# Modulated transformer stack: sparse attention, FFN, gated MLP and latent attention

A Trainium2 kernel in Tile, and a series of changes to it. Each change is traced through the code, then its result is given.

The kernel keeps a 256-token residual `X` on chip, transposed as sixteen blocks of 128 features, and runs an attention layer, an FFN, a gated MLP and a latent-attention layer over it. Weights arrive by DMA in `raw` tiles and are split into `wh` and `wl`; activations are split the same way into `act` tiles, and TensorE adds three products per pair into a PSUM bank. Modulation vectors come from `mod_part` (a multiply and reduce on VectorE) and `mod_cols` (matmuls); for all but `sc1` and `sh1`, the generator `mod_rest` drives both between weight blocks. Tiles rotate through tagged slots, such as `SLOTS` for tag `ab` and `NRAW` for tag `raw`. The dependencies tracked per tile order the engines, while the places where generators are resumed fix the order in which the code writes its instructions.

## The inputs

The reference program's inputs, by name, type and shape:

~~~text
x: float32 [1, 256, 2048]
c: float32 [1, 2048]
w_mod: float32 [1, 2048, 12288]
b_mod: float32 [1, 12288]
norm_attn: float32 [1, 2048]
w_in: float32 [1, 2048, 3664]
attn_sinks: float32 [1, 16]
kv_norm: float32 [1, 256]
w_uk: float32 [1, 16, 256, 64]
w_uv: float32 [1, 16, 256, 64]
rel_bias: float32 [32, 32]
w_out: float32 [1, 2048, 2048]
norm_ffn: float32 [1, 2048]
w_up: float32 [1, 2048, 11264]
conv_w: float32 [1, 3, 5632]
conv_b: float32 [1, 5632]
w_down: float32 [1, 5632, 2048]
norm_final: float32 [2048]
c_2: float32 [1, 2048]
ada_w_2: float32 [2, 2048, 6144]
ada_b_2: float32 [2, 6144]
norm_g_2: float32 [2, 2048]
a_w_in_2: float32 [1, 2048, 12288]
a_ln_g_2: float32 [1, 4096]
a_ln_b_2: float32 [1, 4096]
a_w_s_2: float32 [1, 16, 128, 128]
a_b_s_2: float32 [1, 16, 128]
a_w_out_2: float32 [1, 4096, 2048]
kv_ada_w_2: float32 [2048, 4096]
kv_ada_b_2: float32 [4096]
kv_norm_g_2: float32 [2048]
kv_w_dkv_2: float32 [2048, 576]
kv_g_kva_2: float32 [512]
kv_w_ukv_2: float32 [512, 4096]
kv_g_kn_2: float32 [128]
kv_g_kr_2: float32 [64]
b_w_in_2: float32 [1, 2048, 2560]
b_g_qa_2: float32 [1, 512]
b_w_uq_2: float32 [1, 512, 3072]
b_g_qn_2: float32 [1, 128]
b_g_qr_2: float32 [1, 64]
b_w_out_2: float32 [1, 2048, 2048]
~~~

## The kernel

This version passes the check below. Parts that the changes do not touch are left out, as marked.

~~~python
import math
from contextlib import ExitStack
import numpy as np
import concourse.bacc as bacc
import concourse.bass as bass
import concourse.tile as tile
from concourse import mybir
from concourse.bass_utils import run_bass_kernel_spmd
F32 = mybir.dt.float32
F32R = mybir.dt.float32r
BF16 = mybir.dt.bfloat16
I32 = mybir.dt.int32
AF = mybir.ActivationFunctionType
OP = mybir.AluOpType
AX = mybir.AxisListType
PSUM = bass.MemoryType.PSUM
DRAM = bass.MemoryType.DRAM
P = 128
T = 256
D = 2048
DB = D // P
FF = 5632
GW = 4096
EPS = 1e-6
NEG = -1e30
LOW = -3e38
QF = 11
QG = 8
SLOT = 520
LO = SLOT - T
SLOTS = 36
BUFS = {"t": 9, "pT": 5, "s": 3}
NRAW, NW = 5, 5
WOB = (0, 2)
NPRE, NMID, NF, NG = 3, 2, 6, 5
RP, RWA, RWB, RF, RG, RM = 1.8, 1.25, 1.25, 0.82, 0.5, 0.6
WA = 1024 + 256 + 128 + 128 + 80
LATE = (0, 200, 200)
PAIRS = [(j, 8 + j) for j in range(8)]
COLS = ["sc1", "g1"]
MODS = ["sc1", "sh1", "g1", "sc2", "sh2", "g2", "shA", "scA", "gA", "kvsh", "kvsc", "shB", "scB", "gB"]
def _blocks(w):
    k, n = w.shape
    return w.reshape(k // P, P, n // P, P).transpose(2, 1, 0, 3)
def _cols(v):
    return v.reshape(-1, P).T
def _layout(a):
    c = np.ascontiguousarray
    m = {}
    x = a["x"][0]
    m["xT"] = c(x.reshape(T, DB, P).transpose(2, 1, 0))
    wm, wa, wk = a["w_mod"][0], a["ada_w_2"], a["kv_ada_w_2"]
    bm, ba, bk = a["b_mod"][0], a["ada_b_2"], a["kv_ada_b_2"]
    def col(w, j):
        return w[..., j * D:(j + 1) * D]
    def at(m_, a_, k_):
        return {"sh1": col(m_, 0), "sc1": col(m_, 1), "g1": col(m_, 2), "sh2": col(m_, 3),
                "sc2": col(m_, 4), "g2": col(m_, 5), "shA": col(a_[0], 0), "scA": col(a_[0], 1),
                "gA": col(a_[0], 2), "kvsh": col(k_, 0), "kvsc": col(k_, 1), "shB": col(a_[1], 0),
                "scB": col(a_[1], 1), "gB": col(a_[1], 2)}
# ... lines 61 to 66 left out
    def vec(name, v):
        nonlocal at_
        v = _cols(v)
        off[name] = at_
        at_ += v.shape[1]
        parts.append(v)
# ... lines 73 to 131 left out
def _constants():
# ... lines 133 to 158 left out
    k["cosT"] = np.tile(cos.T, (4, 1))
    k["sinT"] = np.tile(sin.T, (4, 1))
    k["cs"] = np.concatenate([cos.reshape(2, P, 32), sin.reshape(2, P, 32)], 2).transpose(1, 0, 2).reshape(P, 128)
    return {n_: np.ascontiguousarray(v) for n_, v in k.items()}
def _turned(ap):
    return _two(ap)[:, :, ::-1]
def _two(ap):
    return ap.rearrange("p (a b) -> p a b", a=2)
class Build:
    def __init__(self, ctx, nc, tc, ap, off, out):
        self.ctx, self.nc, self.tc, self.ap, self.off, self.out = ctx, nc, tc, ap, off, out
        pool = lambda name, **kw: ctx.enter_context(tc.tile_pool(name=name, **kw))
# ... lines 171 to 180 left out
    def bank(self):
        return self.ps.tile([P, 512], F32, name="bank", tag="bank")
    def tmp(self, tag="t", shape=(P, T), dt=F32, bufs=None):
        return self.tp.tile(list(shape), dt, name=tag, tag=tag, bufs=BUFS.get(tag, bufs))
    def act(self):
        return self.ab.tile([P, SLOT], F32R, name="act", tag="ab")
    def pair(self):
        return self.ab.tile([P, 2, T], F32, name="pair", tag="ab")
    def vec(self, name, j=0, n=1):
        o = self.off[name] + j
        return self.vecs[:, o:o + n]
    def load_const(self, name):
        src = self.ap[name]
        t = self.con.tile(list(src.shape), F32, name="k_" + name)
        self.nc.sync.dma_start(t, src)
        return t
    def evac(self, out, in_, scale=1.0, which=None):
        if which is None:
            self.flip ^= 1
            which = self.flip
        if which:
            self.nc.scalar.activation(out, in_, AF.Copy, scale=scale)
        elif scale == 1.0:
            self.nc.vector.tensor_copy(out, in_)
        else:
            self.nc.vector.tensor_scalar(out, in_, scale, None, op0=OP.mult)
    def split(self, src, turned=False):
        ab = self.act()
        hi, lo = ab[:, :T], ab[:, LO:]
# ... lines 210 to 213 left out
        return ab
    def rsqrt(self, ss, n, scale, more=None):
        nc = self.nc
        x = self.tmp("rs_x", (P, n))
        if more is None:
            nc.vector.tensor_scalar(x, ss, scale, EPS, op0=OP.mult, op1=OP.add)
        else:
            nc.vector.scalar_tensor_tensor(x, ss, scale, more, op0=OP.mult, op1=OP.add)
        h = self.tmp("rs_h", (P, n), I32)
        nc.vector.tensor_scalar(h, x.bitcast(I32), 1, None, op0=OP.arith_shift_right)
        y = self.tmp("rs_i", (P, n), I32)
        nc.vector.tensor_scalar(y, h, -1.0, float(0x5F3759DF), op0=OP.mult, op1=OP.add)
        y = y.bitcast(F32)
        for it in range(3):
            a = self.tmp("rs_a", (P, n))
            nc.vector.scalar_tensor_tensor(a, y, -0.5, x, op0=OP.mult, op1=OP.mult)
            b = self.tmp("rs_b", (P, n))
            nc.vector.tensor_mul(b, a, y)
            z = self.tmp("rs_y", (P, n), bufs=4)
            nc.vector.scalar_tensor_tensor(z, b, 1.5, y, op0=OP.add, op1=OP.mult)
            y = z
        return y
    def diagonal(self, r):
        diag = self.tmp("t", (P, 2, P))
        for tb in range(2):
            self.chain = self.nc.vector.tensor_scalar(diag[:, tb], self.ident, r[:, tb:tb + 1], None, op0=OP.mult).ins
        return diag
    def row(self, diag):
        ps = self.bank()
        self.nc.tensor.matmul(ps[:, :T], self.ones, diag.rearrange("p a b -> p (a b)"), start=True, stop=True)
        out = self.tmp("row", (P, T), bufs=2)
        self.nc.scalar.copy(out, ps[:, :T])
        return out
    def token_sums(self, acc, n=P):
        ps = self.bank()
        for tb in range(2):
            self.nc.tensor.matmul(ps[:, tb:tb + 1], acc[:n, tb * P:(tb + 1) * P], self.ones[:n, :1],
                                  start=True, stop=True)
        return ps[:, :2]
    def add_square(self, acc, src, first, scale=1.0):
        if first:
            self.nc.scalar.activation(acc, src, AF.Square, scale=scale)
        else:
            sq = self.tmp()[:src.shape[0]]
            self.nc.scalar.activation(sq, src, AF.Square, scale=scale)
            self.nc.vector.tensor_add(acc, acc, sq)
    def load(self, src, n=2048):
        raw = self.wp.tile([P, 2048], F32, name="raw", tag="raw", bufs=NRAW)
        self.nc.sync.dma_start(raw[:, :n], src)
        return raw
    def parts(self, raw, lo, hi):
        nc, n = self.nc, hi - lo
        h = self.wp.tile([P, 1024], F32R, name="wh", tag="wh", bufs=NW)
        l = self.wp.tile([P, 1024], F32R, name="wl", tag="wl", bufs=NW)
        nc.scalar.activation(h[:, :n], raw[:, lo:hi], AF.Copy)
        nc.vector.tensor_sub(l[:, :n], raw[:, lo:hi], h[:, :n].bitcast(F32))
        return h, l
    def product(self, ps, hl, xs, first=True, last=True, width=P, ext=0):
        mm = self.nc.tensor.matmul
        h, l = hl
        n = T + ext
        for k, x in enumerate(xs):
            s = slice(k * width, (k + 1) * width)
            mm(ps[:, :n], h[:, s], x[:, :n], start=first and k == 0, stop=False)
            mm(ps[:, :T], h[:, s], x[:, LO:], start=False, stop=False)
            mm(ps[:, :n], l[:, s], x[:, :n], start=False, stop=last and k == len(xs) - 1)
    def weights(self, src, kt, rate):
        raw = self.load(src, kt * P)
        hl = [self.parts(raw, k * P, min(k + 8, kt) * P) for k in range(0, kt, 8)]
        self.step(rate)
        return hl
    def multiplied(self, hl, xs, ext=0):
        ps = self.bank()
        for i, part in enumerate(hl):
            self.product(ps, part, xs[8 * i:8 * i + 8], i == 0, i == len(hl) - 1, ext=ext)
        return ps
    def block(self, src, xs, rate, ext=0):
        return self.multiplied(self.weights(src, len(xs), rate), xs, ext)
    def opening(self, src, n, sums, roots, rest):
        w = [self.weights(src(i), DB, 0) for i in range(NPRE)]
        out = [self.multiplied(w[0], self.xg, 2)]
        diag = self.diagonal(roots(sums()))
        out += [self.multiplied(w[i], self.xg, 2) for i in range(1, NMID)]
        R = self.row(diag)
        out += [self.multiplied(w[i], self.xg, 2) for i in range(NMID, NPRE)]
        with self.tc.issue_after(self.chain):
            rest(0, R)
            for i in range(NPRE, n):
                out.append(self.block(src(i), self.xg, 0, 2))
                rest(i - 2, R)
        return out, R
    def half_blocks(self, src, xs, rate, whole=None, between=None):
        raw = self.load(src)
        out = []
        for e in range(2):
            ps = self.bank()
            if whole is None:
                self.product(ps, self.parts(raw, e * 1024, e * 1024 + 1024), xs)
            else:
                for k, x in enumerate(whole):
                    self.nc.tensor.matmul(ps[:, :T], raw[:, e * 1024 + k * P:e * 1024 + k * P + P], x,
                                          start=k == 0, stop=k == 7)
            out.append(ps[:, :T])
# ... lines 317 to 320 left out
    def token_product(self, banks, hl, xs, width, k0, kt):
        mm = self.nc.tensor.matmul
        h, l = hl
        for kk, x in enumerate(xs):
            s = slice(kk * width, (kk + 1) * width)
            k = k0 + kk
            for tb in range(2):
                xh, xl = x[:, tb * P:(tb + 1) * P], x[:, LO + tb * P:LO + (tb + 1) * P]
                ps = banks[tb][:, :width]
                mm(ps, xh, h[:, s], start=k == 0, stop=False)
                mm(ps, xh, l[:, s], start=False, stop=False)
                mm(ps, xl, h[:, s], start=False, stop=k == kt - 1)
    def token_block(self, srcs, xs, width, rate):
        banks = [self.bank(), self.bank()]
        k = 0
        for src in srcs:
            raw = self.load(src, 4 * width)
            for j in range(2):
                hl = self.parts(raw, j * 2 * width, (j + 1) * 2 * width)
                self.token_product(banks, hl, xs[k:k + 2], width, k, len(xs))
                k += 2
            self.step(rate)
        return banks
    def mod_tile(self, name):
        if name not in self.mod:
            self.mod[name] = [self.con.tile([P, DB], F32, name="m_" + name), 0]
        return self.mod[name][0]
    def condition(self, src):
        if self.c_src == src:
            return
        self.c_src = src
        self.c_all = self.wp.tile([P, D], F32, name="c_all", tag="c_all", bufs=1)
        if src == "c_row":
            self.nc.sync.dma_start(self.c_all[:1], self.ap[src])
            for q in range(4):
                s = slice(q * 512, q * 512 + 512)
                ps = self.bank()
                self.nc.tensor.matmul(ps, self.ones[:1], self.c_all[:1, s], start=True, stop=True)
                self.nc.scalar.activation(self.c_all[:, s], ps, AF.Silu)
        else:
            self.nc.sync.dma_start(self.c_all, self.ap[src].to_broadcast((P, D)))
            self.nc.scalar.activation(self.c_all, self.c_all, AF.Silu)
    def mod_part(self, name, j):
        i = MODS.index(name)
        self.condition("c_row" if i < 6 else "c2_row")
        raw = self.wp.tile([P, D], F32, name="mraw", tag="raw", bufs=NRAW)
        self.nc.sync.dma_start(raw, self.ap["wmods"][i, j])
        out = self.mod_tile(name)
        with self.tc.high_priority(offset=-self.late):
            self.nc.vector.tensor_tensor_reduce(out=raw, in0=raw, in1=self.c_all, scale=1.0,
                                                scalar=self.vec("b_" + name, j), op0=OP.mult, op1=OP.add,
                                                accum_out=out[:, j:j + 1])
        self.mod[name][1] += 1
    def mod_cols(self, name, q):
        nc = self.nc
        bank = self.bank()
        for i in range(2):
            raw = self.load(self.ap["w_cols"][COLS.index(name), q, i])
            for e in range(8):
                r = 32 * (e % 4)
                nc.tensor.matmul(bank[r:r + 32, :T], self.cact[:, 8 * i + e], raw[:, e * T:e * T + T],
                                 start=i == 0 and e < 4, stop=i == 1 and e >= 4)
            if i == 0:
                yield
        line = self.tmp()
        nc.scalar.copy(line, bank[:, :T])
        ps = self.bank()
        for b in range(2):
            nc.tensor.matmul(ps[:, b:b + 1], line[:, b * P:(b + 1) * P], self.ones[:, :1], start=True, stop=True)
        s = slice(2 * q, 2 * q + 2)
        nc.vector.tensor_add(self.mod_tile(name)[:, s], ps[:, :2], self.vec("b_" + name, 2 * q, 2))
        self.mod[name][1] += 2
        yield
    def mod_rest(self):
        for name in MODS[2:]:
            if name in COLS:
                for q in range(8):
                    if q % 2:
                        yield from self.mod_cols(name, q)
                    else:
                        for j in (2 * q, 2 * q + 1):
                            self.mod_part(name, j)
                            yield
            else:
                for j in range(DB):
                    self.mod_part(name, j)
                    yield
    def step(self, rate):
        self.credit += rate
        while self.credit >= 1.0:
            self.credit -= 1.0
            next(self.bg, None)
    def need(self, name):
        while name not in self.mod or self.mod[name][1] < DB:
            next(self.bg)
        return self.mod[name][0]
    def gain(self, g, sc, name):
        out = self.con.tile([P, sc.shape[1]], F32, name=name)
        self.nc.vector.scalar_tensor_tensor(out, sc, 1.0, g, op0=OP.add, op1=OP.mult)
        return out
    def modulated(self, R, gain, shift, blocks, whole=None):
        xs = []
        for a in blocks:
            t = self.tmp()
            self.nc.vector.tensor_mul(t, self.X[:, a], R)
            if whole is None:
                f = self.tmp()
            else:
                if a % 2 == 0:
                    two = self.pair()
                f = two[:, a % 2]
                whole.append(f)
            self.nc.scalar.activation(f, t, AF.Identity, bias=shift[:, a:a + 1], scale=gain[:, a:a + 1])
            xs.append(self.split(f))
        return xs
# ... lines 436 to 456 left out
    def norm_root(self, blocks, feats):
        acc = self.tmp("nacc", bufs=1)
        for i, b in enumerate(blocks):
            self.add_square(acc[:b.shape[0]], b, i == 0)
        return self.rsqrt(self.token_sums(acc, blocks[0].shape[0]), 2, 1.0 / feats)
    def normed(self, blocks, root, gain):
        R = self.row(self.diagonal(root))
        xs = []
        for i, b in enumerate(blocks):
            f = self.tmp()
            self.nc.vector.scalar_tensor_tensor(f, b, gain[:, i:i + 1], R, op0=OP.mult, op1=OP.mult)
            xs.append(self.split(f))
        return xs
    def residual(self, b, ps, gate):
        self.nc.vector.scalar_tensor_tensor(self.X[:, b], ps[:, :T], gate[:, b:b + 1], self.X[:, b],
                                            op0=OP.mult, op1=OP.add)
# ... lines 473 to 493 left out
    def values(self, ps, pT, v0, v1):
        mm = self.nc.tensor.matmul
        mm(ps[:, :T], v0, pT[:, :T], start=True, stop=False)
        mm(ps[:, P:T], v1, pT[:, T:3 * P], start=False, stop=True)
    def attend(self, heads, q, kk, vv, h0, step, mask, sinks, whole):
# ... lines 499 to 513 left out
        for r in range(2):
            for i, (o, n) in enumerate(((0, P), (P, T))):
                nc.scalar.activation(s[:, r, o:o + n], s[:, r, o:o + n], AF.Exp, bias=nm[:, r, i:i + 1],
                                     scale=1.0, accum_out=sums[:, r, i:i + 1])
        if sinks is not None:
            es = self.tmp("a_es", (P, 2, 2))
            for r in range(2):
                nc.scalar.activation(es[:, r], nm[:, r], AF.Exp, bias=sinks[:, heads[r]:heads[r] + 1], scale=1.0)
            t = self.tmp("a_t", (P, 2, 2))
            nc.vector.tensor_add(t, sums, es)
# ... lines 524 to 526 left out
        for r in range(2):
            for i, (o, n) in enumerate(((0, P), (P, T))):
                nc.scalar.activation(s[:, r, o:o + n], s[:, r, o:o + n], AF.Copy, scale=rec[:, r, i:i + 1])
        yield
        pTs = [self.transposed(s[:, r]) for r in range(2)]
        yield
        ps_o = self.bank()
        mm = nc.tensor.matmul
        for r in range(2):
            mm(ps_o[r * 64:r * 64 + 64, :T], vv(r, 0), pTs[r][:, :T], start=True, stop=False)
        for r in range(2):
            mm(ps_o[r * 64:r * 64 + 64, P:T], vv(r, 1), pTs[r][:, T:3 * P], start=False, stop=True)
        if whole is not None:
            self.nc.scalar.copy(_turned(whole), _two(ps_o[:, :T]))
        yield self.split(ps_o[:, :T], turned=True)
    def setup(self):
        nc = self.nc
        self.vecs = self.load_const("vecs")
        self.ones = self.con.tile([P, P], F32, name="ones")
        nc.vector.memset(self.ones, 1.0)
        self.cact = self.con.tile([P, DB, 32], F32, name="cact")
        nc.vector.memset(self.cact, 0.0)
        nc.scalar.activation(self.cact[:, :, 0], self.vec("c", 0, DB), AF.Silu)
        self.c_src = None
        self.X = self.con.tile([P, DB, T], F32, name="X")
        self.acc = self.con.tile([P, T], F32, name="ssacc")
        self.condition("c_row")
        a = self.mod_cols("sc1", 0)
        nc.sync.dma_start(self.X, self.ap["xT"])
        self.ident = self.load_const("ident")
        for q in range(2):
            next(a)
            self.mod_part("sh1", q)
        for k in range(DB):
            self.add_square(self.acc, self.X[:, k], k == 0)
        self.R = self.row(self.diagonal(self.rsqrt(self.token_sums(self.acc), 2, 1.0 / D)))
        self.bg = self.mod_rest()
        self.identb = self.con.tile([P, P], BF16, name="identb")
        nc.vector.tensor_copy(self.identb, self.ident)
    def tables(self, pool):
        nc = self.nc
        self.causal = pool.tile([P, 384], F32, name="causal")
        nc.sync.dma_start(self.causal, self.ap["causal"])
        self.sinks = pool.tile([P, 16], F32, name="sinks")
        nc.sync.dma_start(self.sinks, self.ap["sinks"].to_broadcast((P, 16)))
        onehot, bneg, rel = (self.tmp("pT", (32, n)) for n in (384, 384, 32))
        for t, n in ((onehot, "onehot"), (bneg, "bneg"), (rel, "rel_bias")):
            nc.sync.dma_start(t, self.ap[n])
        ps = self.bank()
        nc.tensor.matmul(ps[:32, :384], rel, onehot, start=True, stop=True)
        bt = self.tmp("pT", (32, 384))
        nc.vector.tensor_add(bt, ps[:32, :384], bneg)
        self.bias = self.dr.tile([32, 384], F32, name="bias")
        nc.sync.dma_start(self.bias, bt)
    def first_attention(self):
        nc, ap = self.nc, self.ap
        with self.tc.tile_pool(name="pa", bufs=1, reuse_waits="tile") as pool:
            isc = 64 ** -0.5 * 16 ** -0.5
            rate = RP
            gain = self.con.tile([P, DB], F32, name="gg1")
            xs = []
            def modulated(blocks):
                s = slice(blocks[0], blocks[-1] + 1)
                nc.vector.scalar_tensor_tensor(gain[:, s], self.mod_tile("sc1")[:, s], 1.0,
                                               self.vec("norm_attn", blocks[0], len(blocks)), op0=OP.add, op1=OP.mult)
                xs.extend(self.modulated(self.R, gain, self.mod_tile("sh1"), blocks))
            sums = [self.bank() for _ in range(7)]
            def tile_of(k):
                raw = self.load(ap["w_a"][k], WA)
                x = xs[k]
                hl = [self.parts(raw, 0, 1024), self.parts(raw, 1024, WA)]
                for i in (12, *range(12)):
                    h, l = hl[i // 8]
                    n = 80 if i == 12 else P
                    s = slice(i % 8 * P, i % 8 * P + n)
                    ps = sums[i // 2][:n, i % 2 * T:i % 2 * T + T]
                    mm = nc.tensor.matmul
                    mm(ps, h[:, s], x[:, :T], start=k == 0 and i % 2 == 0, stop=False)
                    mm(ps, h[:, s], x[:, LO:], start=False, stop=False)
                    mm(ps, l[:, s], x[:, :T], start=False, stop=k == DB - 1 and (i % 2 == 1 or i == 12))
            modulated(range(2))
            for q in range(8):
                if q < 7:
                    a = self.mod_cols("sc1", q + 1)
                    next(a)
                    self.mod_part("sh1", 2 * q + 2)
                tile_of(2 * q)
                if q < 7:
                    next(a)
                    self.mod_part("sh1", 2 * q + 3)
                    modulated(range(2 * q + 2, 2 * q + 4))
                tile_of(2 * q + 1)
                if q == 5:
                    self.tables(pool)
            keys = self.pair()
            kiT = keys[:, 0]
            ps = sums[6]
            nc.scalar.copy(kiT[:64], ps[:64, :T])
            nc.scalar.copy(kiT[64:], ps[:64, :T])
            wiT = self.tmp("t", (16, T))
            nc.scalar.activation(_turned(wiT), _two(ps[64:80, :T]), AF.Copy, scale=isc)
            def taken(i, turned):
                out = self.pair()
                o, ps = out.rearrange("p e t -> p (e t)"), sums[i]
                if turned:
                    o, ps = (z.rearrange("p (a b) -> p a b", a=4) for z in (o, ps))
                    o = o[:, :, ::-1]
                nc.scalar.copy(o, ps)
                return out
            qis = [taken(i, True) for i in range(4)]
            kv = taken(5, False)
            ckv = taken(4, False)
            ps = self.bank()
            wi = pool.tile([P, 2, 16], F32, name="wi")
            for tb in range(2):
# ... lines 642 to 644 left out
            def query(n, between=None):
                if n % 2 == 0:
                    q_pairs.append(self.pair())
                ps = self.bank()
                hl = self.weights(ap["w_q"][n], DB, rate)
                self.product(ps, hl[0], xs[:8], True, False)
                if between is not None:
                    between()
                self.product(ps, hl[1], xs[8:], False, True)
                nc.scalar.activation(_turned(q_pairs[n // 2][:, n % 2]), _two(ps[:, :T]), AF.Copy, scale=0.125)
            idx = pool.tile([P, 384], F32, name="idx")
# ... lines 656 to 665 left out
            va = pool.tile([P, 2, P], F32, name="va")
# ... lines 667 to 670 left out
            work = [idx, pool.tile([P, 384], F32, name="idx2")]
# ... lines 672 to 680 left out
            def whole(j):
                if j % 2 == 0:
                    two = self.pair()
                    pairs.extend((two[:, 0], two[:, 1]))
                return pairs[len(pairs) - 2 + j % 2]
# ... lines 686 to 696 left out
            def values():
                raw = self.load(ap["w_uv"])
                hl = [self.parts(raw, k * 1024, k * 1024 + 1024) for k in range(2)]
                vh.extend(self.pair() for _ in range(4))
                for cb in range(2):
                    s = slice(cb * 512, cb * 512 + 512)
                    banks = [self.bank(), self.bank()]
                    for k in range(2):
                        self.token_product(banks, [x[:, s] for x in hl[k]], cs[k:k + 1], 512, k, 2)
                    for tb in range(2):
                        for e in range(2):
                            self.evac(vh[2 * cb + e][:, tb], banks[tb][:, e * T:e * T + T], which=1)
# ... lines 709 to 719 left out
            for n in range(16):
# ... lines 721 to 733 left out
                if n == 8:
                    pen = work[1]
                    nc.vector.tensor_scalar(pen, idx, LOW / 2, NEG, op0=OP.is_gt, op1=OP.mult)
                    penb = pool.tile([P, 384], BF16, name="penb")
# ... lines 738 to 764 left out
    def ffn(self):
# ... lines 766 to 798 left out
        for q in range(4):
            g2 = self.need("g2")
            if q == 3:
                gA = self.gain(self.vec("nA", 0, DB), self.need("scA"), "ggA0")
                gg = self.con.tile([P, DB], F32, name="ggA")
# ... lines 804 to 813 left out
    def gmlp(self):
# ... lines 815 to 817 left out
        with self.tc.tile_pool(name="pg", bufs=1, reuse_waits="tile") as pool:
# ... lines 819 to 821 left out
            def roots(sums):
                s1e = self.tmp("g_s", (P, 2), bufs=1)
                nc.vector.tensor_scalar(s1e, sums[0], EPS / D, EPS * EPS, op0=OP.mult, op1=OP.add)
                return self.rsqrt(sums[1], 2, 1.0 / D, s1e)
            def sums():
                both.extend((self.token_sums(self.acc), self.token_sums(self.acc2)))
                return both
# ... lines 829 to 835 left out
            def gelu_u(q, e, hl=None):
                pu = self.multiplied(hl or self.weights(ap["w_u"][q * QG + e], DB, rate), xs)
                nc.scalar.activation(um[q][e // 2][:, e % 2], pu[:, :T], AF.Gelu_apprx_tanh)
            v = {}
            st = pool.tile([P, 2, 8, 6], F32, name="st")
            for cg in range(8):
                banks = self.token_block([ap["w_v"][cg, kc] for kc in range(4)], xs, 512, rate)
                for tb in range(2):
                    v[tb, cg] = self.ab.tile([P, 512], F32, name="v", tag="ab")
# ... lines 845 to 851 left out
            ag = pool.tile([P, 2, 2], F32, name="ag")
# ... lines 853 to 865 left out
            def gates(q):
                n = QG // 2
                wst = pool.tile([P, n, P], F32, name="wst", tag="wst", bufs=2)
# ... lines 869 to 871 left out
                bs = pool.tile([P, n, P], F32, name="bs", tag="bs")
# ... lines 873 to 898 left out
            for q in range(4):
# ... lines 900 to 915 left out
                for b2 in range(8):
                    for e, ps in enumerate(self.half_blocks(ap["w_ao"][q, b2], ys, 0 if q == 3 else rate)):
                        b = 2 * b2 + e
                        self.residual(b, ps, gA)
                        if q == 3:
                            xg.append(self.scaled(b, gg))
                            self.add_square(self.acc, self.X[:, b], b == 0)
            self.xg = xg
    def head_roots(self, src, n, width):
        nc = self.nc
        ss = self.tmp("hn_s", (P, 2, n))
        for tb in range(2):
            sq = self.ab.tile([P, n * width], F32, name="sq", tag="ab")
            nc.scalar.activation(sq, src(tb), AF.Square)
            nc.vector.tensor_reduce(ss[:, tb], sq.rearrange("p (a b) -> p a b", a=n), axis=AX.X, op=OP.add)
        return self.rsqrt(ss.rearrange("p a b -> p (a b)"), 2 * n, 1.0 / width)
    def mla(self):
        nc, ap = self.nc, self.ap
        mm = nc.tensor.matmul
        rate = RM
        with self.tc.tile_pool(name="pm", bufs=1, reuse_waits="tile") as pool:
            kvsh = self.need("kvsh")
            self.shifts(self.xg, kvsh)
            shB = self.need("shB")
            gB = self.gain(self.vec("nB", 0, DB), self.need("scB"), "ggB")
            xs = []
            first, R = self.opening(lambda i: ap["w_dkv"][i], 5, lambda: self.token_sums(self.acc),
                                    lambda ss: self.rsqrt(ss, 2, 1.0 / D),
                                    lambda i, R: xs.extend(self.modulated(R, gB, shB, range(8 * i, min(DB, 8 * i + 8)))))
            two = [self.pair(), self.pair()]
            raw_c = [two[i // 2][:, i % 2] for i in range(4)]
            for i in range(4):
                self.finish(raw_c[i], first[i], R, AF.Identity)
            kr = self.pair()[:, 0]
            self.finish(kr, first[4], R, AF.Identity)
            two = [self.pair(), self.pair()]
            raw_q = [two[i // 2][:, i % 2] for i in range(4)]
            for i in range(4):
                self.evac(raw_q[i], self.block(ap["w_bin"][i], xs, rate)[:, :T])
                if i == 0:
                    root_c = self.norm_root(raw_c, 512)
                if i == 1:
                    ck = self.normed(raw_c, root_c, self.vec("kva", 0, 4))
                if i == 2:
                    root_k = self.norm_root([kr[:64]], 64)
            zs = {}
            def gate(i):
                if i % 2 == 0:
                    zs[i // 2] = self.pair()
                ps = self.block(ap["w_bin"][4 + i], xs, rate)
                nc.scalar.activation(zs[i // 2][:, i % 2], ps[:, :T], AF.Silu)
            def fill(n):
                for _ in range(n):
                    next(more, None)
            def gates():
                for i in range(16):
                    gate(i)
                    yield
            more = gates()
            fill(1)
            root_q = self.norm_root(raw_q, 512)
            Rk = self.row(self.diagonal(root_k))
            fill(1)
            trib = pool.tile([P, P], BF16, name="trib")
            tri = self.tmp("t", (P, P))
            nc.sync.dma_start(tri, ap["tri"])
            nc.vector.tensor_copy(trib, tri)
            kn = self.tmp()
            nc.vector.scalar_tensor_tensor(kn, kr, self.vec("gkr"), Rk, op0=OP.mult, op1=OP.mult)
            rot, cosT, sinT = (self.tmp("t", (P, n)) for n in (P, T, T))
            for t, n in ((rot, "rot"), (cosT, "cosT"), (sinT, "sinT")):
                nc.sync.dma_start(t, ap[n])
            ps = self.bank()
            mm(ps[:, :T], rot, kn, start=True, stop=True)
            t1 = self.tmp()
            nc.vector.tensor_mul(t1, ps[:, :T], sinT)
            nc.vector.tensor_mul(kn, kn, cosT)
            krT = pool.tile([P, T], F32, name="krT")
            nc.vector.tensor_add(krT, t1, kn)
            cq = self.normed(raw_q, root_q, self.vec("gqa", 0, 4))
            cs = self.tmp("t", (P, 2, 64))
            nc.sync.dma_start(cs.rearrange("p a b -> p (a b)"), ap["cs"])
            g = self.tmp("t", (P, 64))
            nc.sync.dma_start(g, ap["g_qr"].to_broadcast((P, 64)))
            rc = pool.tile([P, 2, 64], F32, name="rc")
            rsn = pool.tile([P, 2, 64], F32, name="rsn")
            for tb in range(2):
                for s in range(2):
                    nc.vector.tensor_mul(rc[:, tb, s * 32:s * 32 + 32], cs[:, tb, :32], g[:, s * 32:s * 32 + 32])
                nc.vector.scalar_tensor_tensor(rsn[:, tb, :32], cs[:, tb, 32:], -1.0, g[:, 32:], op0=OP.mult, op1=OP.mult)
                nc.vector.tensor_mul(rsn[:, tb, 32:], cs[:, tb, 32:], g[:, :32])
            def keys(c4):
                banks = self.token_block([ap["w_ukv"][c4]], ck, 512, rate)
                rn = self.head_roots(lambda tb: banks[tb], 4, P)
                kk = self.wp.tile([P, 2, 4, P], F32, name="kk", tag="c_all", bufs=1)
                for tb in range(2):
                    nc.vector.tensor_mul(kk[:, tb], banks[tb].rearrange("p (a b) -> p a b", a=4),
                                         rn[:, tb * 4:tb * 4 + 4].unsqueeze(2).to_broadcast([P, 4, P]))
                yield
                kT = [self.pair(), self.pair()]
                for tb in range(2):
                    ps = self.bank()
                    for h in range(4):
                        nc.tensor.transpose(ps[:, h * P:(h + 1) * P], kk[:, tb, h], self.ident)
                    for half in range(2):
                        nc.scalar.activation(kT[half][:, :, tb * P:(tb + 1) * P], _two(ps[:, half * T:half * T + T]),
                                             AF.Copy, scale=self.vec("gkn"))
                yield kT
            def values(c4):
                banks = self.token_block([ap["w_ukv"][4 + c4]], ck, 512, rate)
                vv = [self.pair(), self.pair()]
                for tb in range(2):
                    for half in range(2):
                        self.evac(vv[half][:, tb], banks[tb][:, half * T:half * T + T])
                return vv
            scale = (128 + 64) ** -0.5
            def queries(g):
                banks = self.token_block([ap["w_uq"][g]], cq, 384, rate)
                rn = self.head_roots(lambda tb: banks[tb][:, :T], 2, P)
                rr = self.head_roots(lambda tb: banks[tb][:, T:384], 2, 64)
                both = []
                for tb in range(2):
                    qn = self.tmp("pT", (P, 384))
                    both.append(qn)
                    nc.vector.tensor_mul(_two(qn[:, :T]), _two(banks[tb][:, :T]),
                                         rn[:, tb * 2:tb * 2 + 2].unsqueeze(2).to_broadcast([P, 2, P]))
                    x = self.tmp("t", (P, 2, 64))
                    nc.vector.tensor_mul(x, _two(banks[tb][:, T:384]),
                                         rr[:, tb * 2:tb * 2 + 2].unsqueeze(2).to_broadcast([P, 2, 64]))
                    ro = _two(qn[:, T:384])
                    nc.vector.tensor_mul(ro, x, rc[:, tb].unsqueeze(1).to_broadcast([P, 2, 64]))
                    y = self.tmp("t", (P, 2, 64))
                    for s in range(2):
                        nc.vector.tensor_mul(y[:, :, s * 32:s * 32 + 32], x[:, :, 32 - s * 32:64 - s * 32],
                                             rsn[:, tb, s * 32:s * 32 + 32].unsqueeze(1).to_broadcast([P, 2, 32]))
                    nc.vector.tensor_add(ro, ro, y)
                yield
                qT = self.pair()
                qr = pool.tile([P, T], F32, name="qr", tag="qr", bufs=2)
                for tb in range(2):
                    ps = self.bank()
                    for i in range(3):
                        nc.tensor.transpose(ps[:, i * P:(i + 1) * P], both[tb][:, i * P:(i + 1) * P], self.ident)
                    nc.scalar.activation(qT[:, :, tb * P:(tb + 1) * P], _two(ps[:, :T]), AF.Copy, scale=self.vec("gqn"))
                    nc.scalar.copy(qr[:, tb * P:(tb + 1) * P], ps[:, T:384])
                yield qT, qr
            def weights(qT, qr, kT):
                s = self.tmp("s", (P, 2, 384))
                m3 = self.tmp("b_m3", (P, 2, 3))
                pss = [self.bank(), self.bank()]
                for r, ps in enumerate(pss):
                    q_, k_ = qT[:, r], kT[:, r]
                    mm(ps[:, :P], q_[:, :P], k_[:, :P], start=True, stop=False)
                    mm(ps[:, P:384], q_[:, P:], k_, start=False, stop=False)
                    mm(ps[:, :P], self.identb, trib, start=False, stop=False)
                    mm(ps[:, T:384], self.identb, trib, start=False, stop=False)
                for part in range(2):
                    for r, ps in enumerate(pss):
                        rows = slice(r * 64, r * 64 + 64)
                        if part == 0:
                            mm(ps[:, :P], qr[rows, :P], krT[rows, :P], start=False, stop=False)
                        else:
                            mm(ps[:, P:384], qr[rows, P:], krT[rows, :], start=False, stop=True)
                for r, ps in enumerate(pss):
                    nc.vector.tensor_reduce(m3[:, r], ps[:, :384].rearrange("p (a b) -> p a b", a=3), axis=AX.X, op=OP.max)
                nm = self.tmp("b_nm", (P, 2, 2))
                nc.vector.tensor_max(m3[:, :, 1:2], m3[:, :, 1:2], m3[:, :, 2:3])
                nc.vector.tensor_scalar(nm, m3[:, :, :2], -scale, None, op0=OP.mult)
                sums = self.tmp("b_s", (P, 2, 2))
                for r in range(2):
                    for i, (o, n) in enumerate(((0, P), (P, T))):
                        nc.scalar.activation(s[:, r, o:o + n], pss[r][:, o:o + n], AF.Exp, bias=nm[:, r, i:i + 1],
                                             scale=scale, accum_out=sums[:, r, i:i + 1])
                rec = self.tmp("b_r", (P, 2, 2))
                nc.vector.reciprocal(rec, sums)
                for r in range(2):
                    for i, (o, n) in enumerate(((0, P), (P, T))):
                        nc.vector.tensor_scalar(s[:, r, o:o + n], s[:, r, o:o + n], rec[:, r, i:i + 1], None, op0=OP.mult)
                return s
            def outputs(g, s, vv):
                pTs = [self.transposed(s[:, r]) for r in range(2)]
                yield
                ys = []
                for r in range(2):
                    ps = self.bank()[:, :T]
                    self.values(ps, pTs[r], vv[:, 0, r * P:(r + 1) * P], vv[:, 1, r * P:(r + 1) * P])
                    y = self.tmp()
                    nc.vector.tensor_mul(y, ps, zs[g][:, r])
                    ys.append(self.split(y))
                yield ys
            def project(half, b2, ys, gB):
                for e, ps in enumerate(self.half_blocks(ap["w_bo"][half, b2], ys, rate)):
                    b = 2 * b2 + e
                    self.residual(b, ps, gB)
                    if half == 1:
                        nc.sync.dma_start(self.out[b], self.X[:, b])
            def projects():
                for b2 in range(8):
                    project(0, b2, ys, gB)
                    yield
            ys, ys2 = [], []
            gB = self.need("gB")
            k1, q1 = keys(0), queries(0)
            next(k1)
            next(q1)
            vv = values(0)
            fill(1)
            kT = next(k1)
            q = next(q1)
            for g in range(8):
                if g == 4:
                    more = projects()
                s = weights(*q, kT[g])
                o = outputs(g, s, vv[g])
                if g < 7:
                    q1 = queries(g + 1)
                    next(q1)
                fill(2 if g < 4 else 1)
                if g % 2 == 1 and g < 7:
                    k1 = keys(g // 2 + 1)
                    next(k1)
                    vv += values(g // 2 + 1)
                else:
                    fill(1)
                next(o)
                if g < 4 or g == 5:
                    fill(1)
                if g < 7:
                    if g % 2 == 1:
                        kT += next(k1)
                    q = next(q1)
                (ys if g < 4 else ys2).extend(next(o))
            for b2 in range(8):
                project(1, b2, ys2, gB)
    def all(self, upto=99):
# ... lines 1151 to 1156 left out
        if upto >= 4:
            self.mla()
        else:
            for b in range(DB):
                self.nc.sync.dma_start(self.out[b], self.X[:, b])
def build(arrays, off, upto=99):
    nc = bacc.Bacc("TRN2", target_bir_lowering=False, num_devices=1, dynamic_dma_scratch_size=1024)
    ap = {n: nc.dram_tensor(f"in_{n}_dram", v.shape, mybir.dt.from_np(v.dtype), kind="ExternalInput").ap()
          for n, v in arrays.items()}
    out = nc.dram_tensor("out_0_dram", (DB, P, T), F32, kind="ExternalOutput").ap()
# ... lines 1167 to 1177 left out
~~~

## The check

Each version is built for the chip and then run in the instruction-level simulator with its race detector on. The run must end, and the outputs must be finite and agree with the reference within bounds. A version can fail by a data race (a PSUM bank conflict among them), a semaphore race, a deadlock, NaN or inf, wrong values, a read of memory that it has not written, or a refusal by the build. The simulator fills memory that was never written with NaN and refuses most reads of bytes that still belong to an earlier tile. Tile gives a tile its slot at its first write; tiles of one tag take their slots in the order in which the code first writes them, while other ready work may be reordered; a deadlock over slots is found when the kernel is built.

## Change 1, to the kernel above

~~~diff
--- before.py
+++ after.py
@@ -384,13 +384,13 @@
                 yield
         line = self.tmp()
         nc.scalar.copy(line, bank[:, :T])
+        yield
         ps = self.bank()
         for b in range(2):
             nc.tensor.matmul(ps[:, b:b + 1], line[:, b * P:(b + 1) * P], self.ones[:, :1], start=True, stop=True)
         s = slice(2 * q, 2 * q + 2)
         nc.vector.tensor_add(self.mod_tile(name)[:, s], ps[:, :2], self.vec("b_" + name, 2 * q, 2))
         self.mod[name][1] += 2
-        yield
     def mod_rest(self):
         for name in MODS[2:]:
             if name in COLS:
@@ -552,8 +552,15 @@
         self.acc = self.con.tile([P, T], F32, name="ssacc")
         self.condition("c_row")
         a = self.mod_cols("sc1", 0)
-        nc.sync.dma_start(self.X, self.ap["xT"])
         self.ident = self.load_const("ident")
+        for e in range(2):
+            nc.sync.dma_start(self.X[:, 8 * e:8 * e + 8], self.ap["xT"][:, 8 * e:8 * e + 8])
+            sq = self.wp.tile([P, 8, T], F32, name="sq8", tag="raw", bufs=NRAW)
+            nc.scalar.activation(sq, self.X[:, 8 * e:8 * e + 8], AF.Square)
+            acc = self.acc if e == 0 else self.tmp()
+            nc.vector.tensor_reduce(acc, sq.rearrange("p a t -> p t a"), axis=AX.X, op=OP.add)
+        nc.vector.tensor_add(self.acc, self.acc, acc)
+        self.R = self.row(self.diagonal(self.rsqrt(self.token_sums(self.acc), 2, 1.0 / D)))
         for q in range(2):
             next(a)
             self.mod_part("sh1", q)
@@ -613,6 +620,7 @@
                 tile_of(2 * q)
                 if q < 7:
                     next(a)
+                    next(a, None)
                     self.mod_part("sh1", 2 * q + 3)
                     modulated(range(2 * q + 2, 2 * q + 4))
                 tile_of(2 * q + 1)
~~~

The change moves the last yield of mod_cols ahead of its closing matmuls, adds a two-half sum of squares and self.R to setup, and adds next(a, None) in first_attention. Two things are to be checked: whether self.acc holds each square of X exactly once at every self.R, and whether mod_cols("sc1", 0) reaches its tensor_add before modulated reads those columns.

The new block reduces blocks 0 to 7 into `self.acc` and blocks 8 to 15 into a tile from `self.tmp()`, then adds the two, so the first `self.R` sees sixteen squares once each. The old loop still runs. At `k == 0` `add_square` writes `acc` with the Square activation rather than adding to it, and the other fifteen blocks are added. The second `self.R` also counts every square once, so this place holds.

`mod_cols` now yields once after its first pass and once after `nc.scalar.copy(line, bank[:, :T])`. Its `tensor_add` stands behind the second yield and needs a third resume. In `setup`, `for q in range(2):` resumes `a` twice, and no later line of `setup` resumes it. The local generator is dropped, and columns 0 and 1 of `sc1` are never written.

`first_attention` calls `modulated(range(2))` before its loop, which reads `self.mod_tile("sc1")[:, s]` at columns 0 and 1. The seven generators of the loop are resumed three times each, but they fill columns 2 to 15. The read meets unwritten memory.

Verdict: it reads memory that it has not written, or goes out of bounds.

Result: the version read memory that it had not written, or went out of bounds.

~~~text
RuntimeError: Attempt to read data for sbuf tensor m_sc1_264 (id: 67) accessed memory that's uninitialized
~~~

## Change 2, to the kernel above

~~~diff
--- before.py
+++ after.py
@@ -384,13 +384,13 @@
                 yield
         line = self.tmp()
         nc.scalar.copy(line, bank[:, :T])
+        yield
         ps = self.bank()
         for b in range(2):
             nc.tensor.matmul(ps[:, b:b + 1], line[:, b * P:(b + 1) * P], self.ones[:, :1], start=True, stop=True)
         s = slice(2 * q, 2 * q + 2)
         nc.vector.tensor_add(self.mod_tile(name)[:, s], ps[:, :2], self.vec("b_" + name, 2 * q, 2))
         self.mod[name][1] += 2
-        yield
     def mod_rest(self):
         for name in MODS[2:]:
             if name in COLS:
@@ -552,14 +552,19 @@
         self.acc = self.con.tile([P, T], F32, name="ssacc")
         self.condition("c_row")
         a = self.mod_cols("sc1", 0)
-        nc.sync.dma_start(self.X, self.ap["xT"])
         self.ident = self.load_const("ident")
+        for e in range(2):
+            nc.sync.dma_start(self.X[:, 8 * e:8 * e + 8], self.ap["xT"][:, 8 * e:8 * e + 8])
+            sq = self.wp.tile([P, 8, T], F32, name="sq8", tag="raw", bufs=NRAW)
+            nc.scalar.activation(sq, self.X[:, 8 * e:8 * e + 8], AF.Square)
+            acc = self.acc if e == 0 else self.tmp()
+            nc.vector.tensor_reduce(acc, sq.rearrange("p a t -> p t a"), axis=AX.X, op=OP.add)
+        nc.vector.tensor_add(self.acc, self.acc, acc)
+        self.R = self.row(self.diagonal(self.rsqrt(self.token_sums(self.acc), 2, 1.0 / D)))
         for q in range(2):
             next(a)
             self.mod_part("sh1", q)
-        for k in range(DB):
-            self.add_square(self.acc, self.X[:, k], k == 0)
-        self.R = self.row(self.diagonal(self.rsqrt(self.token_sums(self.acc), 2, 1.0 / D)))
+        next(a, None)
         self.bg = self.mod_rest()
         self.identb = self.con.tile([P, P], BF16, name="identb")
         nc.vector.tensor_copy(self.identb, self.ident)
~~~

The change moves the last yield of mod_cols ahead of its closing matmuls, rebuilds the sum of squares in setup from two halves, and adds next(a, None) there. Two things are to be checked: whether each mod_cols("sc1", q + 1) in first_attention reaches its tensor_add before modulated reads those columns, and whether self.acc covers both halves of X before token_sums.

With its last yield moved, `mod_cols` stops twice: after the pass `i == 0`, and after `nc.scalar.copy(line, bank[:, :T])`. The two closing matmuls and the `tensor_add` into `self.mod_tile(name)[:, s]` run only on a third resume. `setup` gives its generator three, two in `for q in range(2):` and one in `next(a, None)`, so columns 0 and 1 are written before `modulated(range(2))` reads them.

In `first_attention` each `a = self.mod_cols("sc1", q + 1)` gets one `next(a)` before `tile_of(2 * q)` and one after it. That is two resumes, and the next trip rebinds `a`. At `q` 0 the generator is left before its closing matmuls and `tensor_add`, yet `modulated(range(2 * q + 2, 2 * q + 4))` reads columns 2 and 3 of `sc1` for `gain`. No instruction writes them, so that read takes uninitialized memory.

The sum of squares is whole: `self.acc` receives blocks 0 to 7, the `self.tmp()` tile receives blocks 8 to 15, and the `tensor_add` joins them before `token_sums`.

Verdict: it reads memory that it has not written, or goes out of bounds.

Result: the version read memory that it had not written, or went out of bounds.

~~~text
RuntimeError: Attempt to read data for sbuf tensor m_sc1_174 (id: 36) accessed memory that's uninitialized
~~~

## Change 3, to the kernel above

This one passes the check and is taken as given; later changes start from it.

~~~diff
--- before.py
+++ after.py
@@ -384,13 +384,13 @@
                 yield
         line = self.tmp()
         nc.scalar.copy(line, bank[:, :T])
+        yield
         ps = self.bank()
         for b in range(2):
             nc.tensor.matmul(ps[:, b:b + 1], line[:, b * P:(b + 1) * P], self.ones[:, :1], start=True, stop=True)
         s = slice(2 * q, 2 * q + 2)
         nc.vector.tensor_add(self.mod_tile(name)[:, s], ps[:, :2], self.vec("b_" + name, 2 * q, 2))
         self.mod[name][1] += 2
-        yield
     def mod_rest(self):
         for name in MODS[2:]:
             if name in COLS:
@@ -552,14 +552,19 @@
         self.acc = self.con.tile([P, T], F32, name="ssacc")
         self.condition("c_row")
         a = self.mod_cols("sc1", 0)
-        nc.sync.dma_start(self.X, self.ap["xT"])
         self.ident = self.load_const("ident")
+        for e in range(2):
+            nc.sync.dma_start(self.X[:, 8 * e:8 * e + 8], self.ap["xT"][:, 8 * e:8 * e + 8])
+            sq = self.wp.tile([P, 8, T], F32, name="sq8", tag="raw", bufs=NRAW)
+            nc.scalar.activation(sq, self.X[:, 8 * e:8 * e + 8], AF.Square)
+            acc = self.acc if e == 0 else self.tmp()
+            nc.vector.tensor_reduce(acc, sq.rearrange("p a t -> p t a"), axis=AX.X, op=OP.add)
+        nc.vector.tensor_add(self.acc, self.acc, acc)
+        self.R = self.row(self.diagonal(self.rsqrt(self.token_sums(self.acc), 2, 1.0 / D)))
         for q in range(2):
             next(a)
             self.mod_part("sh1", q)
-        for k in range(DB):
-            self.add_square(self.acc, self.X[:, k], k == 0)
-        self.R = self.row(self.diagonal(self.rsqrt(self.token_sums(self.acc), 2, 1.0 / D)))
+        next(a, None)
         self.bg = self.mod_rest()
         self.identb = self.con.tile([P, P], BF16, name="identb")
         nc.vector.tensor_copy(self.identb, self.ident)
@@ -613,6 +618,7 @@
                 tile_of(2 * q)
                 if q < 7:
                     next(a)
+                    next(a, None)
                     self.mod_part("sh1", 2 * q + 3)
                     modulated(range(2 * q + 2, 2 * q + 4))
                 tile_of(2 * q + 1)
~~~

## Change 4, on top of change 3

~~~diff
--- before.py
+++ after.py
@@ -32,7 +32,7 @@
 BUFS = {"t": 9, "pT": 5, "s": 3}
 NRAW, NW = 5, 5
 WOB = (0, 2)
-NPRE, NMID, NF, NG = 3, 2, 6, 5
+NPRE, NF, NG = 3, 6, 5
 RP, RWA, RWB, RF, RG, RM = 1.8, 1.25, 1.25, 0.82, 0.5, 0.6
 WA = 1024 + 256 + 128 + 128 + 80
 LATE = (0, 200, 200)
@@ -291,11 +291,14 @@
         return self.multiplied(self.weights(src, len(xs), rate), xs, ext)
     def opening(self, src, n, sums, roots, rest):
         w = [self.weights(src(i), DB, 0) for i in range(NPRE)]
-        out = [self.multiplied(w[0], self.xg, 2)]
+        out = [self.bank() for _ in range(2)]
+        self.product(out[0], w[0][0], self.xg[:8], True, False, ext=2)
         diag = self.diagonal(roots(sums()))
-        out += [self.multiplied(w[i], self.xg, 2) for i in range(1, NMID)]
+        self.product(out[0], w[0][1], self.xg[8:], False, True, ext=2)
+        self.product(out[1], w[1][0], self.xg[:8], True, False, ext=2)
         R = self.row(diag)
-        out += [self.multiplied(w[i], self.xg, 2) for i in range(NMID, NPRE)]
+        self.product(out[1], w[1][1], self.xg[8:], False, True, ext=2)
+        out += [self.multiplied(w[i], self.xg, 2) for i in range(2, NPRE)]
         with self.tc.issue_after(self.chain):
             rest(0, R)
             for i in range(NPRE, n):
@@ -581,8 +584,10 @@
         nc.tensor.matmul(ps[:32, :384], rel, onehot, start=True, stop=True)
         bt = self.tmp("pT", (32, 384))
         nc.vector.tensor_add(bt, ps[:32, :384], bneg)
+        return bt
+    def table_out(self, bt):
         self.bias = self.dr.tile([32, 384], F32, name="bias")
-        nc.sync.dma_start(self.bias, bt)
+        self.nc.sync.dma_start(self.bias, bt)
     def first_attention(self):
         nc, ap = self.nc, self.ap
         with self.tc.tile_pool(name="pa", bufs=1, reuse_waits="tile") as pool:
@@ -622,8 +627,10 @@
                     self.mod_part("sh1", 2 * q + 3)
                     modulated(range(2 * q + 2, 2 * q + 4))
                 tile_of(2 * q + 1)
-                if q == 5:
-                    self.tables(pool)
+                if q == 4:
+                    bt = self.tables(pool)
+                if q == 6:
+                    self.table_out(bt)
             keys = self.pair()
             kiT = keys[:, 0]
             ps = sums[6]
@@ -958,11 +965,11 @@
             raw_q = [two[i // 2][:, i % 2] for i in range(4)]
             for i in range(4):
                 self.evac(raw_q[i], self.block(ap["w_bin"][i], xs, rate)[:, :T])
-                if i == 0:
+                if i == 1:
                     root_c = self.norm_root(raw_c, 512)
-                if i == 1:
+                if i == 2:
                     ck = self.normed(raw_c, root_c, self.vec("kva", 0, 4))
-                if i == 2:
+                if i == 3:
                     root_k = self.norm_root([kr[:64]], 64)
             zs = {}
             def gate(i):
@@ -1127,6 +1134,7 @@
             vv = values(0)
             fill(1)
             kT = next(k1)
+            fill(1)
             q = next(q1)
             for g in range(8):
                 if g == 4:
@@ -1136,7 +1144,7 @@
                 if g < 7:
                     q1 = queries(g + 1)
                     next(q1)
-                fill(2 if g < 4 else 1)
+                fill(2 if g == 3 else 1)
                 if g % 2 == 1 and g < 7:
                     k1 = keys(g // 2 + 1)
                     next(k1)
~~~

The change interleaves the first products in opening, splits the bias store into table_out, delays three norm steps in mla, and redistributes the fill calls. Two things are to be checked: whether bt keeps its pT slot and contents until table_out stores it, and whether gates() writes both halves of every zs pair before more is rebound to projects().

`tables` takes four tiles of tag `pT` (`onehot`, `bneg`, `rel`, `bt`) out of five slots. A slot is given back only after every access to its tile, and the DMA in `table_out` at `q == 6` is an access to `bt`. A later `pT` tile that takes this slot therefore waits for that store instead of overwriting it, and the store itself needs no `pT` slot. `bt` is kept.

`gates()` needs sixteen resumes, one per `gate(i)`. Ahead of the loop over `g` stand four calls of `fill(1)`: after `more = gates()`, after `Rk`, after `values(0)` and after `kT = next(k1)`. Trips 0 to 3 add 3, 2, 3 and 3, since `fill(2 if g == 3 else 1)` gives two only at `g` 3. The total is 15, so `gate(14)` is the last to run before `more = projects()` drops the generator.

`gate(14)` gives `zs[7]` its slot and writes half 0; half 1 belonged to `gate(15)`. At `g` 7, `nc.vector.tensor_mul(y, ps, zs[g][:, r])` with `r` 1 reads that half, whose bytes still belong to an earlier tile of tag `ab`. The simulator refuses such a read.

Verdict: it reads memory that it has not written, or goes out of bounds.

Result: the version read memory that it had not written, or went out of bounds.

~~~text
RuntimeError: Attempt to read data for sbuf tensor pair_24969 (id: 3519) accessed memory that's potentially conflicting with
  - act_22206 (line 186, 
~~~
